# A change to a kernel

A Trainium2 kernel in Tile. Each change is traced through the code before it is run; then its result is given, and at the end why.

## The inputs

From the reference program:

~~~python
D_MODEL = 1024
BATCH = 1
SEQ = 1024
DEPTH = 1
CTX_LEN = 256
GRID_W = 64
N_HEADS = 16
N_KV_HEADS = 4
GROUP = N_HEADS // N_KV_HEADS
HEAD_DIM = D_MODEL // N_HEADS
ATTN_WIDTH = N_HEADS * HEAD_DIM
KV_WIDTH = N_KV_HEADS * HEAD_DIM
WINDOW = 128
Q_BLOCK = 128
ROPE_BASE = 10000.0
CONV_WIDTH = D_MODEL
CONV_SIZE = 3
N_EXPERTS = 16
EXPERT_FF = D_MODEL
CAPACITY_FACTOR = 2
N_MOD = 6
IN_WIDTH = ATTN_WIDTH + 2 * KV_WIDTH + 3 * CONV_WIDTH + 2 * D_MODEL
EPS = 1e-6
NEG_INF = -1e30
kernel_name = "hybrid_gated_swa_shortconv_ecmoe_dit"
_drawn_inputs = setup_inputs
def setup_inputs(seed: int = 0) -> dict:
    key = jax.random.key(seed)
    ks = jax.random.split(key, 20)
    f32 = jnp.float32
    def nrm(k, shape, scale):
        return jax.random.normal(k, shape, f32) * scale
    return {
        'x': nrm(ks[0], (BATCH, SEQ, D_MODEL), 1.0),
        'c': nrm(ks[1], (BATCH, D_MODEL), 1.0),
        'ctx': nrm(ks[2], (BATCH, CTX_LEN, D_MODEL), 1.0),
        'c_ctx': nrm(ks[3], (D_MODEL,), 1.0),
        'w_mod': nrm(ks[4], (DEPTH, D_MODEL, N_MOD * D_MODEL), 0.5 * D_MODEL ** -0.5),
        'b_mod': nrm(ks[5], (DEPTH, N_MOD * D_MODEL), 0.02),
        'norm1_g': 1.0 + nrm(ks[6], (DEPTH, D_MODEL), 0.02),
        'w_in': nrm(ks[7], (DEPTH, D_MODEL, IN_WIDTH), D_MODEL ** -0.5),
        'attn_sink': nrm(ks[8], (DEPTH, N_KV_HEADS, GROUP), 0.5),
        'conv_w': nrm(ks[9], (DEPTH, CONV_SIZE, CONV_WIDTH), CONV_SIZE ** -0.5),
        'w_proj_attn': nrm(ks[10], (DEPTH, ATTN_WIDTH, D_MODEL), ATTN_WIDTH ** -0.5),
        'w_proj_conv': nrm(ks[11], (DEPTH, CONV_WIDTH, D_MODEL), CONV_WIDTH ** -0.5),
        'w_out': nrm(ks[12], (DEPTH, D_MODEL, D_MODEL), D_MODEL ** -0.5),
        'norm2_g': 1.0 + nrm(ks[13], (DEPTH, D_MODEL), 0.02),
        'w_router': nrm(ks[14], (DEPTH, D_MODEL, N_EXPERTS), D_MODEL ** -0.5),
        'w_exp_gate': nrm(ks[15], (DEPTH, N_EXPERTS, D_MODEL, EXPERT_FF), D_MODEL ** -0.5),
        'w_exp_up': nrm(ks[16], (DEPTH, N_EXPERTS, D_MODEL, EXPERT_FF), D_MODEL ** -0.5),
        'w_exp_down': nrm(ks[17], (DEPTH, N_EXPERTS, EXPERT_FF, D_MODEL), EXPERT_FF ** -0.5),
        'final_norm_g': 1.0 + nrm(ks[18], (D_MODEL,), 0.02),
    }
def setup_inputs(seed=0):
    import zlib
    import numpy as np
    out = dict(_drawn_inputs(seed))
    spreads = {}
    factors = {'ctx': 15.206,
     'b_mod': 2.909,
     'norm1_g': 6.835,
     'attn_sink': 8.0,
     'norm2_g': 43.393,
     'final_norm_g': 8.52,
     'c_ctx': 4.507}
    for name, (base, spread) in spreads.items():
        noise = np.random.default_rng([zlib.crc32(name.encode()), seed]).standard_normal(out[name].shape)
        drawn = base * np.exp(spread * noise) if base else spread * noise
        out[name] = jnp.asarray(drawn.astype(out[name].dtype))
    for name, factor in factors.items():
        out[name] = (out[name] * factor).astype(out[name].dtype)
    return out
~~~

## The kernel

This version passes the check below. Parts that the changes do not touch are left out, as marked.

~~~python
from contextlib import ExitStack, nullcontext
import concourse.bass as bass
import concourse.tile as tile
from concourse import mybir
from concourse._compat import with_exitstack
from concourse.masks import make_identity
F32 = mybir.dt.float32
FR = mybir.dt.float32r
BF = mybir.dt.bfloat16
I32 = mybir.dt.int32
AF = mybir.ActivationFunctionType
OP = mybir.AluOpType
PSUM = bass.MemoryType.PSUM
DRAM = bass.MemoryType.DRAM
T, D, L = 1024, 1024, 256
NT, NK = T // 128, D // 128
H, G, HD = 16, 4, 64
# ... lines 18 to 22 left out
def hybrid_layer(ctx, tc, x, c, cx, c_ctx, w_mod, b_mod, norm1_g, w_in, attn_sink, conv_w,
                 w_pa, w_pc, w_out, norm2_g, w_router, w_g, w_u, w_d, final_g,
# ... lines 25 to 37 left out
    consts = ctx.enter_context(tc.tile_pool(name="consts", bufs=1))
    ps = ctx.enter_context(tc.tile_pool(name="ps", bufs=1, space=PSUM))
    dram = ctx.enter_context(tc.tile_pool(name="dram", bufs=1, space=DRAM))
    wide = ExitStack()
    def new_wide():
        wide.close()
        return wide.enter_context(tc.tile_pool(name="wide", bufs=1, space=PSUM, side="right", reuse_waits="tile"))
    psa = new_wide()
    def psA():
        return psa.tile([128, 1024], F32, name="psA", bufs=2)
    def psT():
        return ps.tile([128, 512], F32, name="psT", bufs=2)
    banks = ExitStack()
    def new_banks():
        banks.close()
        return banks.enter_context(tc.tile_pool(name="banks", bufs=1, space=PSUM, reuse_waits="tile"))
    def one_tile():
        return new_banks().tile([128, 1024], F32, name="pair")
    def two_tiles():
        pool = new_banks()
        return [lambda n=n: pool.tile([128, 512], F32, name=n) for n in ("psB", "psF")]
    psB, psF = two_tiles()
    qd = dram.tile([G, NT, 128, 512], F32, name="qd")
    kd = dram.tile([G, 128, 2, T + L], F32, name="kd")
# ... lines 62 to 67 stand in the diff
    yd = dram.tile([NK, 128, T], F32, name="yd")
    sums = [dram.tile([4, NK // 2, 128, 512], F32, name=f"sums{i}") for i in range(2)]
    xd = dram.tile([4, 2, 128, 4, 512], F32, name="xd")
    mc_cm = tc.tile_pool(name="mc", bufs=1)
    mc = mc_cm.__enter__()
    stage_cm = tc.tile_pool(name="stage", bufs=1)
    stage = stage_cm.__enter__()
    hx_cm = tc.tile_pool(name="hx", bufs=1)
    hxp = hx_cm.__enter__()
    for kh, th in ((0, 0), (1, 1), (0, 1), (1, 0)):
        for hl in range(2):
            hxp.tile([128, 4, 512], F32, name=f"x{hl}{kh}{th}")
    X = {}
    xc_cm = tc.tile_pool(name="xc", bufs=1, side="right")
    xcp = xc_cm.__enter__()
    qk_cm = tc.tile_pool(name="qk", bufs=1, side="right", reuse_waits="tile")
    qk = qk_cm.__enter__()
    xts, wms = {}, {}
    def x_dma(t):
        if t < 4:
            if t % 2 == 0:
                xts[t] = hxp.tile([128, 2, D], F32, name=("x011", "x111")[t // 2])
                xts[t], xts[t + 1] = xts[t][:, 0], xts[t][:, 1]
        elif t < 6:
            xts[t] = qk.tile([128, D], F32, name=("v2", "t2")[t - 4])
        elif t < NT:
            if t == 6:
                xts[6] = xcp.tile([128, 2, D], F32, name="hcl")
                xts[6], xts[7] = xts[6][:, 0], xts[6][:, 1]
        else:
            xts[t] = xcp.tile([128, D], F32, name="xt", bufs=2)
# ... lines 99 to 101 left out
    def mod_load(n):
# ... lines 103 to 107 left out
        for part in ((slice(0, 4), slice(4, 8)) if n == 0 else (slice(0, 8),)):
            nc.sync.dma_start(out=wms[n][:, part], in_=src[:, part])
    crow = xcp.tile([16, 128], F32, name="crow")
    rows = stage.tile([48, 128], F32, name="gs", bufs=2)
    bm = b_mod.rearrange("o (j k p) -> (o j k) p", p=128, k=8)
# ... lines 113 to 132 left out
    prow = psT()
# ... lines 134 to 149 left out
    onehot = consts.tile([128, 4], F32, name="onehot")
    jsh = mc.tile([128, 10], I32, name="jsh")
    ksh = mc.tile([128, 8], F32, name="ksh")
    def small_tables():
# ... lines 154 to 157 left out
        prow = psT()
        nc.tensor.transpose(prow[:, 0:48], rows, ident[0:48, 0:48])
        nc.vector.tensor_copy(out=cols[:, 24:48], in_=prow[:, 24:48])
        nc.vector.tensor_scalar(nsink, sink, -1.0, None, op0=OP.mult)
        nc.vector.memset(ones, 1.0)
        for i in range(3):
            nc.vector.tensor_scalar(onehot[:, i:i + 1], ones, float(i == 1), None, op0=OP.mult)
    def first_cols():
        prow = psT()
# ... lines 167 to 181 left out
    hch = xcp.tile([128, NK, L], FR, name="hch")
    hcl = xcp.tile([128, NK, L], FR, name="hcl")
# ... lines 184 to 190 left out
    def norm_sum(t):
        xn = xts[t]
        junk = psA() if t < 4 else qk.tile([128, D], F32, name="t1", bufs=2)
        nc.scalar.activation(out=junk, in_=xn, func=AF.Square, accum_out=ss[:, t:t + 1])
        nc.vector.tensor_scalar(ss[:, t:t + 1], ss[:, t:t + 1], 1.0 / D, EPS, op0=OP.mult, op1=OP.add)
        nc.gpsimd.tensor_tensor(out=rr[:, t:t + 1], in0=ss[:, t:t + 1], in1=nhalf[:, 0:1], op=OP.pow)
    def norm_mult(t):
        nc.vector.tensor_scalar(xts[t], xts[t], rr[:, t:t + 1], None, op0=OP.mult)
# ... lines 199 to 207 left out
    def mod_mult(n, h):
# ... lines 209 to 211 left out
        wh, wl = mws.pop((n, h))
# ... lines 213 to 216 left out
    def mod_take(jb):
        mr = xcp.tile([4, 512], F32, name="mr")
        nc.vector.tensor_copy(out=mr, in_=mps.pop(jb))
# ... lines 220 to 225 left out
    def mod_cols(jb, pc):
# ... lines 227 to 233 left out
        nc.vector.tensor_tensor(out=mA[:, k2], in0=mA[:, k2], in1=bc(cols[:, 16 + jb * 2:18 + jb * 2]), op=OP.mult)
        nc.vector.tensor_tensor(out=mS[:, k2], in0=ms[:, 0], in1=bc(cols[:, jb * 2:2 + jb * 2]), op=OP.add)
    def turn_cols(ts, k):
        pt = psT()
# ... lines 238 to 240 left out
    def modulate(pt, k, dh, dl, s):
        mt = qk.tile([128, 512], F32, name="ks", bufs=2)[:, 0:pt.shape[-1]]
        A, S = mA[:, k, s:s + 1], mS[:, k, s:s + 1]
        nc.scalar.activation(out=dh, in_=pt, func=AF.Identity, scale=A, bias=S)
        if k % 2:
            nc.scalar.activation(out=mt, in_=pt, func=AF.Identity, scale=A, bias=S)
        else:
            nc.vector.tensor_scalar(mt, pt, A, S, op0=OP.mult, op1=OP.add)
        nc.vector.tensor_tensor(out=dl, in0=mt, in1=dh.bitcast(F32), op=OP.subtract)
    def modulate_part(pt, k, hf):
        if k % 4 == 0:
            for hl in range(2):
                X[hl, k // 4, hf] = hxp.tile([128, 4, 512], FR, name=f"x{hl}{k // 4}{hf}")
        modulate(pt, k, X[0, k // 4, hf][:, k % 4], X[1, k // 4, hf][:, k % 4], 0)
# ... lines 255 to 261 left out
    def gate_half(blk, half, st):
        if half == 1 and blk + 1 < 2 * NK:
            gate_load(blk + 1)
        wh, wl = st[blk]
        pf = psB() if "alone" in st and half == 1 else psF()
        ts = slice(half * 512, half * 512 + 512)
        for k in range(NK):
            mm3(wh[:, k], wl[:, k], [(pf, X[0, k // 4, half][:, k % 4], X[1, k // 4, half][:, k % 4])],
                first=(k == 0), last=(k == NK - 1))
            if k < NK - 1:
                yield
        gs = stage.tile([128, 512], F32, name="gs", bufs=2)
        nc.scalar.copy(out=gs, in_=pf)
        nc.sync.dma_start(out=gd[blk // 8, blk % 8, :, ts], in_=gs)
        yield
    def filler():
        for n in range(2 * 2 * NK):
            yield from gate_half(n // 2, n % 2 ^ (n // 2 == 2 * NK - 1), gst)
    fill = filler()
    def pour(n):
        for _ in range(n):
            next(fill, None)
# ... lines 284 to 296 left out
    for jb in range(4):
        wraw.append(wpart_load(KV0, jb))
# ... lines 299 to 307 left out
    def rope_pair(pv, nh, t0):
# ... lines 309 to 311 left out
        nc.vector.tensor_tensor(out=t1, in0=pv, in1=cosb[:, t0:t0 + 2, None, :].to_broadcast([128, 2, nh, HD]),
                                op=OP.mult)
        pr = pv.rearrange("p t h (a s f) -> p t h a s f", a=2, s=2)
        t2r = t2.rearrange("p t h (a s f) -> p t h a s f", a=2, s=2)
        for s in range(2):
            for t in range(2):
                nc.vector.tensor_tensor(out=t2r[:, t, :, :, s], in0=pr[:, t, :, :, 1 - s],
                                        in1=sinb[:, t0 + t, None, :, s].to_broadcast([128, nh, 2, 16]), op=OP.mult)
# ... lines 320 to 334 left out
    def kv_post(pa, ci, t0):
# ... lines 336 to 355 left out
        for t in range(2):
            for hl, kx in ((0, kh), (1, kl)):
                pt = psT().bitcast(FR)
                for g in range(G):
                    nc.tensor.transpose(pt[:, g * 128:(g + 1) * 128], kx[:, t, g].rearrange("p a d -> p (a d)"), identr)
                ks = qk.tile([128, G, 128], FR, name="ks", bufs=2)
                eng = nc.vector.tensor_copy if hl else nc.scalar.copy
                eng(out=ks, in_=pt.bitcast(F32).rearrange("p (g b) -> p g b", g=G))
                nc.scalar.dma_start(out=kd[:, :, hl, (kc + t) * 128:(kc + t + 1) * 128].rearrange("g p f -> p g f"),
                                    in_=ks.bitcast(F32))
    def q_post(pa, qg, t0):
# ... lines 367 to 370 left out
        for t in range(2):
            for gg in range(2):
                pt = psT().bitcast(FR)
# ... lines 374 to 376 left out
                qs = qk.tile([128, 512], FR, name="ks",bufs=2) if gg else qk.tile([128, 512], FR, name="qs", bufs=2)
                eng = nc.vector.tensor_copy if gg else nc.scalar.copy
                eng(out=qs, in_=pt.bitcast(F32))
                nc.scalar.dma_start(out=qd[qg * 2 + gg, t0 + t], in_=qs.bitcast(F32))
    wg = []
    acc = [acc_pair(psA()), acc_pair(psA())]
    def step(k, pairs):
        for a in pairs:
            for t in range(2):
                nat_part(acc[a][:, t], wg, hx(0), hx(1), 2 * a + t, k)
    with tc.manual_schedule(engines={mybir.EngineType.PE, mybir.EngineType.DVE, mybir.EngineType.Activation}):
# ... lines 388 to 443 left out
        acc.append(acc_pair(one_tile()))
        for k in range(NK):
            modulate_part(pts[k], k, 1)
            if k + 2 < NK:
                pts.append(turn_cols(range(4, NT), k + 2))
# ... lines 449 to 452 left out
    kv_post(acc[0], 0, 0)
    todo = [(KV0, hx(0), hx(1), 6, kv_post, 0), (KV0, hc(hch), hc(hcl), 0, kv_post, 1)]
    for qg in range(2):
        for t0 in range(0, NT, 2):
            todo.append((qg * 512, hx(0), hx(1), t0, q_post, qg))
    wc0 = KV0
    lates = [lambda: kv_post(acc[1], 0, 2), lambda: kv_post(acc[2], 0, 4)]
    for n, (c0, ah, al, t0, post, arg) in enumerate(todo):
# ... lines 461 to 471 left out
        if n == 0:
            lates.pop(0)()
        lates.pop(0)()
# ... lines 475 to 481 left out
        lates.append(lambda p=post, pa=pa, a=arg, t=t0: p(pa, a, t))
    late = lates.pop()
    late()
    pour(16)
    qk_cm.__exit__(None, None, None)
    xc_cm.__exit__(None, None, None)
    at_cm = tc.tile_pool(name="at", bufs=1, side="right", reuse_waits="tile")
    at = at_cm.__enter__()
    class Unit:
        def __init__(self, g, i):
# ... lines 492 to 498 left out
            self.q2 = at.tile([128, 512], FR, name="q2", bufs=4)
            (nc.sync if g or i > 1 else nc.gpsimd).dma_start(out=self.q2.bitcast(F32), in_=qd[g, i])
            if i == 0 and g > 0:
                self.load_v(g)
            self.l4 = at.tile([128, 4], F32, name="l4", bufs=4)
            self.nm4 = at.tile([128, 4], F32, name="nm4", bufs=4)
            self.pr = []
            self.th = {}
            self.po = None
        def load_k(self, g):
            kvt[g] = (at.tile([128, 2, T + L], FR, name="k2t", bufs=2), at.tile([128, 10, 128], FR, name="v2t", bufs=2))
            (nc.sync if g else nc.gpsimd).dma_start(out=kvt[g][0].bitcast(F32), in_=kd[g])
        def load_v(self, g):
            nc.sync.dma_start(out=kvt[g][1].bitcast(F32), in_=vd[g])
        def scores(self, h):
            n, g = self.n, self.g
            mo = {0: 1, NT - 1: 5}.get(self.i, 0)
            sp = psA()
            lq = self.q2[:, h * 128:(h + 1) * 128]
# ... lines 518 to 530 stand in the diff
            es = at.tile([128, 4], F32, name="es", bufs=2)
            l4 = self.l4
            nc.vector.tensor_tensor(out=es, in0=sink[:, self.g * 4:self.g * 4 + 4], in1=self.nm4, op=OP.add)
            nc.scalar.activation(out=es, in_=es, func=AF.Exp)
            nc.vector.tensor_tensor(out=l4, in0=l4, in1=es, op=OP.add)
            nc.vector.reciprocal(out=l4, in_=l4)
            for h in range(4):
                nc.gpsimd.tensor_scalar(self.pr[h], self.pr[h], l4[:, h:h + 1], 1.0, op0=OP.mult, op1=OP.mult)
        def turn(self, ci):
            pt = psT()
            for h in range(4):
                nc.tensor.transpose(pt[:, h * 128:(h + 1) * 128], self.pr[h][:, ci * 128:(ci + 1) * 128], ident)
            th = at.tile([128, 512], FR, name="th", bufs=3)
            tl = at.tile([128, 512], FR, name="tl", bufs=3)
            nc.scalar.copy(out=th, in_=pt)
            nc.vector.tensor_tensor(out=tl, in0=pt, in1=th.bitcast(F32), op=OP.subtract)
            self.th[ci] = (th, tl)
        def values(self, ci):
            if ci == 0:
                self.po = psB()
            th, tl = self.th.pop(ci)
            last = len(self.chunks) - 1
            nc.tensor.matmul(self.po, lhsT=self.v2t[:, self.chunks[ci]], rhs=th, start=(ci == 0), stop=False)
# ... lines 554 to 565 stand in the diff
        add, sub = ((lambda o, a, b, op=op: nc.gpsimd.tensor_tensor(out=o, in0=a, in1=b, op=op)) for op in (OP.add, OP.subtract))
        r = [raw_tile(), raw_tile()]
        t1, t2, t3, t4 = r[0][:, 0:512], r[0][:, 512:1024], r[1][:, 0:512], r[1][:, 512:1024]
        sub(t1, part(0, 0, 1), part(0, 0, 0))
        sub(t2, part(1, 0, 1), part(1, 0, 0))
        add(t1, t1, t2)
        yield
        sub(t3, part(0, 1, 1), part(0, 0, 1))
        sub(t4, part(1, 1, 1), part(1, 0, 1))
        add(t3, t3, t4)
        yield
        sub(t2, part(0, 1, 1), t1)
        add(t2, t2, part(1, 1, 1))
        sub(t4, part(0, 1, 0), t2)
        add(t4, t4, part(1, 1, 0))
        yield
        for n in range(2):
            hi = stage.tile([128, 2, 512], FR, name="whi", bufs=2)
            lo = stage.tile([128, 2, 512], FR, name="wlo", bufs=2)
            rv = r[n].rearrange("p (a b) -> p a b", a=2)
            nc.scalar.copy(out=hi, in_=rv)
            nc.vector.tensor_tensor(out=lo, in0=rv, in1=hi.bitcast(F32), op=OP.subtract)
            for hl, v in ((0, hi), (1, lo)):
                nc.sync.dma_start(out=xd[n * 2:n * 2 + 2, hl, :, ks].rearrange("n p f -> p n f"), in_=v.bitcast(F32))
    def sums_of(eng, which, ks, p11, p12, p21, p22):
        for o_, a, b in ((p11, p12, p11), (p12, p22, p12), (p22, p22, p11), (p21, p21, p22)):
            eng.tensor_tensor(out=o_, in0=a, in1=b, op=OP.subtract)
# ... lines 593 to 650 stand in the diff
    msk = at.tile([128, 9, 128], F32, name="msk")
    nc.gpsimd.dma_start(out=msk, in_=masks)
    units.append(Unit(*order[1]))
    units[0].load_v(0)
    for u in units:
        for h in range(4):
            u.scores(h)
# ... lines 658 to 663 stand in the diff
        units.append(nxt)
        nch = len(cur.chunks)
        for s in range(nch + 1):
            if s < nch:
                cur.turn(s)
            if nxt and s < 4:
                nxt.scores(s)
                if s == 3:
# ... lines 672 to 682 stand in the diff
    mp = mp_cm.__enter__()
    def mp_slot(i):
        return mp.tile([128, 1024], F32, name=f"mp{i}")
    tx_cm = tc.tile_pool(name="tx", bufs=1, side="right", reuse_waits="tile")
    tx = tx_cm.__enter__()
    gst["alone"] = True
    for n, nm in ((0, "t1"), (2, "t3"), (3, "t4"), (1, "t2")):
        X[nm] = [tx.tile([128, 4, 512], FR, name=f"{nm}{hl}") for hl in range(2)]
        for hl in range(2):
            nc.sync.dma_start(out=X[nm][hl].bitcast(F32), in_=xd[n, hl])
            pour(3)
    pour(1000)
    banks.close()
    wide.close()
    psB, psF = two_tiles()
    psa = new_wide()
    def spread_row(dst, src):
        nc.sync.dma_start(out=dst[0:1], in_=src)
        for hf in range(2):
            hs = slice(hf * 512, hf * 512 + 512)
            pt = psT()
# ... lines 704 to 716 left out
    tmpp = tmp_cm.__enter__()
    tt = nc.vector.tensor_tensor
    cols3 = [(w_in, c0 + m * 128) for m in range(4) for c0 in (C0, U0, B0)]
    cols3 += [(w, m * 128) for w in (w_pa, w_pc) for m in range(4)]
    NP = len(cols3)
    k0, k1 = slice(0, 4), slice(4, 8)
    def split2(src, hi, lo):
        nc.scalar.copy(out=hi, in_=src)
        tt(out=lo, in0=src, in1=hi.bitcast(F32), op=OP.subtract)
        return hi, lo
    def split_big(src):
        return split2(src, *[stage.tile([128, 8, 128], FR, name=nm, bufs=2) for nm in ("whi", "wlo")])
    class Pair:
# ... lines 730 to 735 left out
        def sums13(self):
            r0, r1 = self.r
            self.sa = raw_tile().rearrange("p (a b) -> p a b", a=8)
            tt(out=self.sa[:, k0], in0=r1[:, k0], in1=r1[:, k1], op=OP.add)
            tt(out=self.sa[:, k1], in0=r0[:, k0], in1=r1[:, k0], op=OP.subtract)
# ... lines 741 to 744 left out
        def sums24(self):
            r0, r1 = self.r
            tt(out=r1[:, k0], in0=self.sa[:, k0], in1=r0[:, k0], op=OP.subtract)
            tt(out=r1[:, k1], in0=r0[:, k1], in1=r1[:, k0], op=OP.subtract)
# ... lines 749 to 752 left out
        def banks(self):
            self.b = [psT(), psT(), psB(), psF()] if self.n % 2 else [psa.tile([128, 512], F32, name=f"w{c}") for c in range(4)]
# ... lines 755 to 759 left out
        def quad(self, q):
            b = self.b
            i, hs, p, u = ((0, h1, b[0], self.u2), (1, h0, b[1], self.u2), (1, h1, self.p57, self.u2), (0, h0, b[3], None))[q]
            if self.kind == 0:
                if q == 0:
                    st["cs"] = [mp_slot(0), mp_slot(1)]
                o_ = st["cs"][i][:, hs]
                if u is None:
                    nc.scalar.copy(out=o_, in_=p)
                else:
                    tt(out=o_, in0=p, in1=u, op=OP.add)
                return
            if self.kind < 3:
                o_ = st["cs" if self.kind == 1 else "y"][i][:, hs]
            else:
                o_ = mps[self.m + 4 * i][:, hs]
            if u is not None:
                v = self.v[q % 2] if self.n == NP - 1 else tmp()
                tt(out=v, in0=p, in1=u, op=OP.add)
                p = v
                if self.n == 11:
                    later.append((q, o_, p))
                    return
                if self.kind < 4 and self.n >= 10:
                    nc.gpsimd.tensor_tensor(out=o_, in0=p, in1=o_, op=OP.mult)
                    self.y_out(q)
                    return
            if self.kind == 4:
                v = p if u is not None else self.v[q % 2] if self.n == NP - 1 else tmp()
                tt(out=v, in0=p, in1=self.sig[q], op=OP.mult)
                tt(out=o_, in0=o_, in1=v, op=OP.add)
                return
            tt(out=o_, in0=p, in1=o_, op=OP.mult)
            self.y_out(q)
        def y_out(self, q):
            if self.kind == 2 and q > 1:
                i = 3 - q
                nc.sync.dma_start(out=yd[self.m + 4 * i], in_=st["y"][i])
                if q == 3:
                    st["ys"] = (1, self.m, *[st["y"][a][:, b] for a in range(2) for b in (h0, h1)])
        def conv(self, i, part):
            if part == 0:
                if i == 0:
                    st["y"] = [mp_slot(2), mp_slot(3)]
                self.cw = [cols[:, 24 + s * 8 + self.m + 4 * i:25 + s * 8 + self.m + 4 * i] for s in range(3)]
            z, o_, cw = st["cs"][i], st["y"][i], self.cw
            if part == 0:
                nc.scalar.activation(out=o_, in_=z, func=AF.Copy, scale=cw[1])
                nc.vector.scalar_tensor_tensor(out=o_[:, 1:], in0=z[:, :-1], scalar=cw[0], in1=o_[:, 1:], op0=OP.mult, op1=OP.add)
            else:
                nc.vector.scalar_tensor_tensor(out=o_[:, :-1], in0=z[:, 1:], scalar=cw[2], in1=o_[:, :-1], op0=OP.mult, op1=OP.add)
# ... lines 811 to 822 left out
    def o_late(ks):
        st["o"] = o_rows(ks, mp_slot(7), [stage.tile([128, 512], F32, name="gs", bufs=2) for th in range(2)])
    takes = (("t1", (tx, "t1")), ("t3", (tx, "t3")), ("b11", (0, 0)), ("b22", (1, 1)), ("t4", (tx, "t4")), ("t2", (tx, "t2")), ("b21", (1, 0)))
    opsets = [{nm: X[nm] for nm in ("t1", "t2", "t3", "t4")}, {}, {}]
    for kh, th in ((0, 0), (1, 0), (1, 1)):
        opsets[0][f"b{kh + 1}{th + 1}"] = [X[hl, kh, th] for hl in range(2)]
    def op_load(which, j):
        nm, at_ = takes[j]
        if nm[0] == "t":
            hi, lo = (tx.tile([128, 4, 512], FR, name=f"{nm}{hl}") for hl in range(2))
            src = sums[which][("t1", "t3", "t2", "t4").index(nm)].rearrange("k p f -> p k f")
        else:
            kh, th = at_
            hi, lo = (hxp.tile([128, 4, 512], FR, name=f"x{hl}{kh}{th}") for hl in range(2))
            ts = slice(th * 512, th * 512 + 512)
            if which:
                src = yd[kh * 4:kh * 4 + 4, :, ts].rearrange("k p f -> p k f")
            else:
                src = od[kh * 512:kh * 512 + 512, ts].rearrange("(k p) f -> p k f", p=128)
        nc.sync.dma_start(out=lo.bitcast(F32), in_=src)
        opsets[which + 1][nm] = [hi, lo]
    def op_split(which, j):
# ... lines 845 to 848 left out
        for eng, ks in parts:
            nc.scalar.copy(out=hi[:, ks], in_=lo[:, ks].bitcast(F32))
            eng.tensor_tensor(out=lo[:, ks], in0=lo[:, ks].bitcast(F32), in1=hi[:, ks].bitcast(F32), op=OP.subtract)
    st, prev, later = {}, None, []
    def late_mults():
        for q, o_, p in later:
            nc.gpsimd.tensor_tensor(out=o_, in0=p, in1=o_, op=OP.mult)
        prev.y_out(2)
        prev.y_out(3)
    mps = [None] * NK
    turn = {}
    def at_turn(n, slot, f):
        turn.setdefault(n * 7 + slot, []).append(f)
    for which, n in ((0, 12), (1, 16)):
        for j in range(7):
            at_turn(n - 1, j + 1, lambda which=which, j=j: op_load(which, j))
            at_turn(n - 1, j + (5 if (which, j) == (0, 2) else 4), lambda which=which, j=j: op_split(which, j))
# ... lines 866 to 871 stand in the diff
        at_turn(0, b + 3, lambda: sums_out(*st["o"]))
    at_turn(12, 5, late_mults)
    def gate_rows(p):
        for i in range(2):
            m = p + 4 * i
            mps[m] = mp_slot((0, 4, 2, 6)[p] + i)
            nc.sync.dma_start(out=mps[m], in_=gd[0, m])
    def gate_sigmoid(p):
        for i in range(2):
            nc.scalar.activation(out=mps[p + 4 * i], in_=mps[p + 4 * i], func=AF.Sigmoid)
    for p in range(4):
        at_turn(12 + p, 1, lambda p=p: gate_rows(p))
        at_turn(12 + p, 5, lambda p=p: gate_sigmoid(p))
    rtc = stage.tile([128, 2, NK], F32, name="rtc")
    wr = stage.tile([128, NK, E], F32, name="wr")
    wrg = stage.tile([128, NK, 2, E], FR, name="wrg")
    bb = stage.tile([128, E], F32, name="bb")
    def router_load():
        nc.sync.dma_start(out=wr, in_=w_router.rearrange("(k p) e -> p k e", p=128))
        nc.sync.dma_start(out=rtc, in_=rowd[1:3].rearrange("j (k p) -> p j k", p=128))
    at_turn(13, 2, router_load)
    wo_raw = []
    def wo_load(j, t):
        k = KO[j]
        nc.sync.dma_start(out=t, in_=w_out[k * 128:(k + 1) * 128])
        wo_raw.append(t)
    woh, wol = [None] * NK, [None] * NK
    def out_weight(j):
# ... lines 900 to 903 left out
        tt(out=wol[k], in0=wo_raw[j], in1=woh[k].bitcast(F32), op=OP.subtract)
# ... lines 905 to 910 left out
    at_turn(NP - 1, 2, lambda: wo_load(2, stage.tile([128, 1024], F32, name="whi", bufs=2)))
    for j in range(3):
        at_turn(NP - 1, 3 + j, lambda j=j: early_weight(j))
    KO = (0, 4, 1, 5, 2, 6, 3, 7)
    in_order = tc.manual_schedule(engines={mybir.EngineType.PE, mybir.EngineType.DVE, mybir.EngineType.Activation,
                                           mybir.EngineType.Pool, mybir.EngineType.SP})
    in_order.__enter__()
# ... lines 918 to 920 left out
    for n in range(NP):
# ... lines 922 to 926 left out
        for slot in range(7):
# ... lines 928 to 945 left out
            elif slot == 1:
# ... lines 947 to 950 left out
                tt(out=cur.p57, in0=cur.b[1], in1=cur.s5, op=OP.add)
            elif slot == 2:
# ... lines 953 to 963 left out
            elif slot == 3:
# ... lines 965 to 967 left out
            elif slot == 4:
# ... lines 969 to 977 left out
            elif slot == 5:
# ... lines 979 to 981 left out
                if not last:
                    cur.u2 = tmp()
                    tt(out=cur.u2, in0=cur.b[2], in1=cur.s1, op=OP.add)
            elif slot == 6:
                if nxt:
                    nxt.sums24()
            for f in turn.pop(n * 7 + slot, ()):
                f()
        prev, cur = cur, nxt
    assert not turn
    tmp_cm.__exit__(None, None, None)
    tx_cm.__exit__(None, None, None)
    me_cm = tc.tile_pool(name="me", bufs=1, side="right", reuse_waits="tile")
    mep = me_cm.__enter__()
# ... lines 996 to 999 left out
    def merged_lo(m, qs):
        for q in qs:
            tt(out=ml[q][m // 4][:, m % 4], in0=mps[m][:, q * 256:(q + 1) * 256], in1=mh[q][m // 4][:, m % 4].bitcast(F32),
# ... lines 1003 to 1017 left out
    tt(out=prev.u2, in0=prev.b[2], in1=prev.s1, op=OP.add)
# ... lines 1019 to 1028 left out
    rp = rp_cm.__enter__()
    g1r = stage.tile([128, 1024], F32, name="wlo", bufs=2)
    bcast_row(g1r, rowd[0:1])
    sh2r = stage.tile([128, 1024], F32, name="whi", bufs=2)
    g2nr = stage.tile([128, 1024], F32, name="whi", bufs=2)
    bcast_row(sh2r, rowd[1:2])
    bcast_row(g2nr, rowd[2:3])
# ... lines 1036 to 1041 left out
    ro = ro_cm.__enter__()
# ... lines 1043 to 1050 left out
    def out_proj(t, js, pa, cs=halves):
        ts = slice((t % 2) * 128, (t % 2) * 128 + 128)
        for j in js:
            k = KO[j]
            for a, ws in ((mh, (woh, wol)), (ml, (woh,))):
                for w in ws:
# ... lines 1057 to 1063 left out
    def residual(x1t, pa, cs=slice(0, 1024)):
        nc.vector.tensor_tensor(out=pa[:, cs], in0=pa[:, cs], in1=g1r[:, cs], op=OP.mult)
        nc.vector.tensor_tensor(out=x1t[:, cs], in0=x1t[:, cs], in1=pa[:, cs], op=OP.add)
    def square(t, x1t, pa, cs, acc):
        nc.scalar.activation(out=pa[:, cs], in_=x1t[:, cs], func=AF.Square, accum_out=acc)
    def norm(t):
        nc.vector.tensor_scalar(ss2[:, t:t + 1], ss2[:, t:t + 1], 1.0 / D, EPS, op0=OP.mult, op1=OP.add)
# ... lines 1071 to 1073 left out
    def normed(t, x1t):
        nc.vector.scalar_tensor_tensor(out=x1t, in0=x1t, scalar=r2[:, t:t + 1], in1=g2nr, op0=OP.mult, op1=OP.mult)
        nc.gpsimd.tensor_tensor(out=x1t, in0=x1t, in1=sh2r, op=OP.add)
        nc.gpsimd.dma_start(out=hd[t * 128:(t + 1) * 128], in_=x1t)
    def turn_x1(x1t, k0, kn):
        pt = psT()[:, 0:kn * 128]
        for j in range(kn):
            nc.tensor.transpose(pt[:, j * 128:(j + 1) * 128], x1t[:, (k0 + j) * 128:(k0 + j + 1) * 128], ident)
        eng = nc.scalar.copy if k0 % 8 == 0 else nc.vector.tensor_copy
        xT = stage.tile([128, 4, 128], F32, name="gs", bufs=2)
        eng(out=xT[:, 0:kn], in_=pt.rearrange("p (a b) -> p a b", a=kn))
        return [xT[:, j] for j in range(kn)]
    def turn_split(x1t):
        lo = stage.tile([128, NK, 128], FR, name="wlo", bufs=2)
        xT = []
        for kk in (slice(0, 4), slice(4, 8)):
            pt = psT()
# ... lines 1091 to 1099 left out
    def logits(xT):
        pl = psT()[0:2 * E, 0:128]
# ... lines 1102 to 1107 left out
    def route_turned(t, lT):
        pl = psT()[:, 0:2 * E]
        nc.tensor.transpose(pl, lT, ident[0:2 * E, 0:2 * E])
        route(t, pl)
    def route_mm(xT, pl, ks):
        for k in ks:
            nc.tensor.matmul(pl, lhsT=xT[k], rhs=wr[:, k], start=(k == 0), stop=(k == NK - 1))
    def route(t, pl):
        sm = ro.tile([128, 2], F32, name="sm", bufs=2)
        lg = ro.tile([128, E], F32, name="lg", bufs=2)
        nc.vector.scalar_tensor_tensor(out=lg, in0=pl[:, 0:E], scalar=r2[:, t:t + 1], in1=bb, op0=OP.mult, op1=OP.add)
        if t < NT - 1:
            nc.vector.scalar_tensor_tensor(out=lg, in0=pl[:, E:2 * E], scalar=r2[:, t:t + 1], in1=lg, op0=OP.mult, op1=OP.add)
        nc.vector.tensor_reduce(out=sm[:, 0:1], in_=lg, axis=mybir.AxisListType.X, op=OP.max, negate=True)
        nc.scalar.activation(out=lg, in_=lg, func=AF.Exp, bias=sm[:, 0:1], accum_out=sm[:, 1:2])
        nc.vector.reciprocal(out=sm[:, 1:2], in_=sm[:, 1:2])
        rep = ro.tile([128, E, 8], F32, name="rep", bufs=2)
        nc.vector.tensor_scalar(rep, lg[:, :, None].to_broadcast([128, E, 8]), sm[:, 1:2], None, op0=OP.mult)
        nc.vector.tensor_copy(out=aff[:, t], in_=rep[:, :, 0])
        reps[t] = rep
    def repeat(t):
        ts = slice(t * 128, (t + 1) * 128)
        nc.tensor.transpose(pair[:, ts], reps.pop(t).rearrange("p e j -> p (e j)"), ident)
# ... lines 1131 to 1133 left out
    def router_row():
        pl = psT()
# ... lines 1136 to 1139 left out
        nc.vector.tensor_tensor(out=wr, in0=wr, in1=rtc[:, 1, :, None].to_broadcast([128, NK, E]), op=OP.mult)
# ... lines 1141 to 1143 left out
    def router_spread(bc):
        pl = psT()
# ... lines 1146 to 1182 left out
    for t in range(2, NT - 1):
# ... lines 1184 to 1187 left out
        if t == 2:
            in_order.__exit__(None, None, None)
        with tc.manual_schedule(engines={mybir.EngineType.PE, mybir.EngineType.DVE, mybir.EngineType.Activation}):
            if t == 2:
# ... lines 1192 to 1196 left out
                normed(0, xs.pop(0))
# ... lines 1198 to 1209 left out
            normed(t - 1, xs.pop(t - 1))
# ... lines 1211 to 1217 left out
    pas = [psa.tile([128, 512 if n < 2 else 1024], F32, name=f"part{n}")[:, 0:parts[n].stop - parts[n].start] for n in (2, 0, 1)]
    pas = pas[1:] + pas[:1]
    def part(n, js):
        ts = slice((t % 2) * 128, (t % 2) * 128 + 128)
        for j in js:
            k = KO[j]
            for a, ws in ((mh, (woh, wol)), (ml, (woh,))):
                for w in ws:
                    nc.tensor.matmul(pas[n], lhsT=a[t // 2][k // 4][:, k % 4, ts], rhs=w[k][:, parts[n]],
                                     start=(j == 0 and a is mh and w is woh), stop=(j == NK - 1 and a is ml))
    def residual_part(n):
        cs, pa = parts[n], pas[n]
        nc.vector.tensor_tensor(out=pa, in0=pa, in1=g1r[:, cs], op=OP.mult)
# ... lines 1231 to 1234 left out
    with tc.manual_schedule(engines={mybir.EngineType.PE, mybir.EngineType.DVE, mybir.EngineType.Activation}):
        part(0, range(0, 5))
        repeat(t - 2)
        xT = turn_split(xs[t - 1])
        part(0, range(5, NK))
        residual_part(0)
        part(1, range(2))
        lT = logits(xT)
        part(1, range(2, 4))
        route_turned(t - 1, lT)
        square_part(0)
        normed(t - 1, xs.pop(t - 1))
        part(1, range(4, NK))
# ... lines 1248 to 1250 left out
        part(2, range(3))
        pl = psT()[:, 0:E]
# ... lines 1253 to 1256 left out
        part(2, range(3, 6))
        xT += turn_x1(x1t, 4, 7 - 4)
        nc.vector.tensor_tensor(out=sst, in0=ssp[:, 0:1], in1=ssp[:, 1:2], op=OP.add)
        nc.vector.tensor_scalar(sst, sst, 1.0 / D, EPS, op0=OP.mult, op1=OP.add)
        part(2, range(6, NK))
# ... lines 1262 to 1265 left out
        nc.vector.scalar_tensor_tensor(out=sst, in0=ssp[:, 2:3], scalar=1.0 / D, in1=sst, op0=OP.mult, op1=OP.add)
# ... lines 1267 to 1272 left out
    nc.scalar.activation(out=hx2, in_=x1t, func=AF.Copy, scale=r2[:, t:t + 1])
    nc.gpsimd.tensor_tensor(out=hx2, in0=hx2, in1=g2nr, op=OP.mult)
    nc.gpsimd.tensor_tensor(out=hx2, in0=hx2, in1=sh2r, op=OP.add)
    nc.gpsimd.dma_start(out=hd[t * 128:(t + 1) * 128], in_=hx2)
    hx_cm.__exit__(None, None, None)
    stage_cm.__exit__(None, None, None)
    mo_cm = tc.tile_pool(name="mo", bufs=1, reuse_waits="tile")
    mo = mo_cm.__enter__()
    for nm, shape in (("xeh", [128, NK, 128]), ("xel", [128, NK, 128])):
        mo.tile(shape, FR, name=nm)
# ... lines 1283 to 1287 left out
    early = ring[:22] + [(mo, nm) for nm in ("hhh", "hhl")] + ring[22:]
# ... lines 1289 to 1291 left out
    mats.append((w_d, E - 1))
    loaded = []
    def load_unit(eng):
        n = unit_no[0]
        unit_no[0] += 1
        pool, nm = early[n] if n < len(early) else ring[(n - len(early)) % len(ring)]
        raw = pool.tile([128, 1024], F32, name=nm)
        (w, e), k = mats[n // NK], n % NK
        eng.dma_start(out=raw, in_=w[e][k * 128:k * 128 + 128])
        loaded.append(raw)
    split_no = [0]
    def wunit():
        if not loaded:
            load_unit(nc.sync)
        raw = loaded.pop(0)
        split_no[0] += 1
        hi = mo.tile([128, 1024], FR, name="part", bufs=8)
        lo = mo.tile([128, 1024], FR, name="part", bufs=8)
        nc.scalar.copy(out=hi, in_=raw)
        eng = nc.gpsimd if split_no[0] <= 3 else nc.vector
        eng.tensor_tensor(out=lo, in0=raw, in1=hi.bitcast(F32), op=OP.subtract)
# ... lines 1313 to 1417 left out
    def transpose_split(src, n):
        h_ = mo.tile([128, NK, 128], FR, name=n + "h", bufs=1)
        l_ = mo.tile([128, NK, 128], FR, name=n + "l", bufs=1)
        for kk in range(2):
# ... lines 1422 to 1425 left out
            ks = slice(kk * 4, kk * 4 + 4)
# ... lines 1427 to 1488 left out
    hh, _ = gate_up(0, lambda: [pick([e]) for e in range(2, 4)])
    first.__exit__(None, None, None)
    turn_x(1)
    for e in range(E):
        prev = hh
        if e + 1 < E:
            if e + 2 < E:
                fetch(e + 2)
            hh, tt = gate_up(e + 1, lambda: transpose_split(prev, "hh"))
# ... lines 1498 to 1501 left out
        else:
            tt = transpose_split(prev, "hh")
# ... lines 1504 to 1506 left out
        if e == E - 2:
            identb = mo.tile([128, 128], BF, name="part", bufs=8)
            nc.scalar.copy(out=identb, in_=ident)
            oneh = one_hot(E - 1)
            po = psT().bitcast(BF)
# ... lines 1512 to 1523 left out
    yt = [mo.tile([128, 1024], FR, name="part", bufs=8) for _ in range(2)]
# ... lines 1525 to 1539 left out
        o_ = mo.tile([128, 1024], F32, name="part", bufs=8)
# ... lines 1541 to 1561 left out
def _tables():
    import numpy as np
    row = np.repeat(np.arange(T // 64, dtype=np.float32), 64)
# ... lines 1565 to 1591 left out
def kernel(**inputs):
# ... lines 1593 to 1599 left out
    for name, a in [(n, inputs[n]) for n in _INS] + list(zip(_TABS, _tables())):
        a = _np.ascontiguousarray(a)
        arrays[f"in_{name}_dram"] = a
        args.append(nc.dram_tensor(f"in_{name}_dram", a.shape, _mybir.dt.from_np(a.dtype), kind="ExternalInput").ap())
    for i, (shape, dtype) in enumerate(_OUTS):
        dt = _mybir.dt.from_np(_np.dtype(dtype))
        args.append(nc.dram_tensor(f"out_{i}_dram", shape, dt, kind="ExternalOutput").ap())
# ... lines 1607 to 1611 left out
~~~

## The check

Each version is built for the chip and then run in the instruction-level simulator with its race detector on. The run must end, and the outputs must be finite and agree with the reference within bounds. A version can fail by a data race, a semaphore race, a deadlock, NaN or inf, wrong values, a read of memory that it has not written, or a refusal by the build. The simulator fills memory that was never written with NaN and refuses most reads of bytes that still belong to an earlier tile. Tile gives a tile its slot at its first write; tiles of one tag take their slots in the order in which the code first writes them, while other ready work may be reordered; a deadlock over slots is found when the kernel is built. The race detector takes semaphore waits and drains, with what follows from them, as order. Queue order serves between TensorE's matmuls and transposes, except in the row-tile case below; on another engine it does not order a compute instruction's write after an earlier compute instruction's read, whatever the distance. It also counts as data races, when nothing orders them, two engines on one PSUM bank and 32-partition quadrant, reads included; two matmuls from different row tiles of one tiling mode into one bank and quadrant; and two Pool instructions in which different Q7 cores both read or both write the same 16 partitions, the cores being counted from each operand's start partition. A wait on an engine's compute instruction covers its earlier compute instructions. Most reads of SBUF or PSUM bytes last written under another tensor's name are refused, padding included.

## Change 1, to the kernel above

~~~diff
--- before.py
+++ after.py
@@ -62,6 +62,7 @@
     vd = dram.tile([G, 128, 10, 128], F32, name="vd")
     od = dram.tile([H * HD, T], F32, name="od")
     rowd = dram.tile([4, D], F32, name="rowd")
+    rowp = dram.tile([4, 128, D], F32, name="rowp")
     hd = dram.tile([T, D], F32, name="hd")
     md = dram.tile([T, D], F32, name="md")
     gd = dram.tile([2, NK, 128, T], F32, name="gd")
@@ -518,13 +519,12 @@
             for (o, k0, kn) in ((512 - n, self.js[0] * 128, n), (512, T, L)):
                 nc.tensor.matmul(sp[:, o:o + kn], lhsT=lq, rhs=self.k2t[:, 0, k0:k0 + kn], start=True, stop=False)
                 nc.tensor.matmul(sp[:, o:o + kn], lhsT=lq, rhs=self.k2t[:, 1, k0:k0 + kn], start=False, stop=True)
-            sn = at.tile([128, 640], F32, name="sn", bufs=3)[:, 0:n + L]
+            p = at.tile([128, 640], F32, name="p", bufs=12)[:, 0:n + L]
             nc.vector.tensor_tensor_reduce(
-                out=sn, in0=sp[:, 512 - n:768],
+                out=p, in0=sp[:, 512 - n:768],
                 in1=msk.rearrange("p a b -> p (a b)")[:, mo * 128:mo * 128 + n + L], op0=OP.add, op1=OP.min,
                 scale=-0.125, scalar=nsink[:, g * 4 + h:g * 4 + h + 1], accum_out=self.nm4[:, h:h + 1])
-            p = at.tile([128, 640], F32, name="p", bufs=12)[:, 0:n + L]
-            nc.scalar.activation(out=p, in_=sn, func=AF.Exp, scale=-1.0, bias=self.nm4[:, h:h + 1],
+            nc.scalar.activation(out=p, in_=p, func=AF.Exp, scale=-1.0, bias=self.nm4[:, h:h + 1],
                                  accum_out=self.l4[:, h:h + 1])
             self.pr.append(p)
         def normalise(self):
@@ -554,12 +554,11 @@
             nc.tensor.matmul(self.po, lhsT=self.v2t[:, self.chunks[ci]], rhs=tl, start=False, stop=(ci == last))
             if ci == last:
                 g, i, po = self.g, self.i, self.po
-                ot = at.tile([64, 512], F32, name="ot", bufs=2)
-                oo = at.tile([64, 512], F32, name="oo", bufs=2)
+                ot = at.tile([64, 512], F32, name="ot", bufs=3)
                 nc.scalar.copy(out=ot, in_=po[64:128])
-                nc.vector.tensor_tensor(out=oo, in0=po[0:64], in1=ot, op=OP.add)
+                nc.vector.tensor_tensor(out=ot, in0=po[0:64], in1=ot, op=OP.add)
                 nc.sync.dma_start(out=od[g * 256:(g + 1) * 256, i * 128:(i + 1) * 128].rearrange("(h d) q -> d h q", h=4),
-                                  in_=oo.rearrange("d (h q) -> d h q", h=4))
+                                  in_=ot.rearrange("d (h q) -> d h q", h=4))
     def x_sums(ks):
         def part(hl, kh, th):
             return X[hl, kh, th].bitcast(F32)[:, ks]
@@ -593,58 +592,52 @@
     def sums_out(which, ks, p11, p12, p21, p22):
         for n, p in enumerate((p11, p12, p22, p21)):
             nc.sync.dma_start(out=sums[which][n, ks], in_=p)
-    def o_rows(ks, p1, p2):
-        nc.sync.dma_start(out=p1, in_=od[ks * 128:(ks + 1) * 128])
+    def o_rows(ks, p1, p2, eng=nc.sync):
+        eng.dma_start(out=p1, in_=od[ks * 128:(ks + 1) * 128])
         for th in range(2):
-            nc.sync.dma_start(out=p2[th], in_=od[512 + ks * 128:512 + (ks + 1) * 128, th * 512:th * 512 + 512])
+            eng.dma_start(out=p2[th], in_=od[512 + ks * 128:512 + (ks + 1) * 128, th * 512:th * 512 + 512])
         return 0, ks, p1[:, 0:512], p1[:, 512:1024], *p2
     os_cm = tc.tile_pool(name="os", bufs=1)
     osp = os_cm.__enter__()
     def mod_row(n):
         part = n + 2
-        acc = osp.tile([128, 1024], F32, name="o1")
         def load(k):
-            w = osp.tile([128, 1024], F32, name="o2")
+            w = osp.tile([128, 1024], F32, name="w", bufs=2)
             nc.gpsimd.dma_start(out=w, in_=w_mod[k * 128:(k + 1) * 128, part * 1024:part * 1024 + 1024])
-            return w
-        w = load(0)
-        yield
+            ws.append(w)
+        if n == 0:
+            load(0)
+            load(1)
+            yield
+        acc = osp.tile([128, 1024], F32, name="acc", bufs=2)
         for k in range(NK):
+            w = ws.pop(0)
             nc.gpsimd.tensor_scalar(w if k else acc, w, sf[:, 0, k:k + 1], 1.0, op0=OP.mult, op1=OP.mult)
             if k:
                 nc.gpsimd.tensor_tensor(out=acc, in0=w, in1=acc, op=OP.add)
-            if k < NK - 1:
-                w = load(k + 1)
-                yield
-        small = osp.tile([128, 1024], F32, name="o2")
-        br, nr = small[0:2, 0:512], small[0:2, 512:1024]
-        nc.gpsimd.dma_start(out=br, in_=b_mod[:, part * 1024:part * 1024 + 1024].rearrange("o (h f) -> (o h) f", h=2))
-        if part == 4:
-            nc.gpsimd.dma_start(out=nr, in_=norm2_g.rearrange("o (h f) -> (o h) f", h=2))
-        yield
-        pf = psT()[0:2]
-        for hf in range(2):
-            nc.tensor.matmul(pf, lhsT=onehot[:, 1 - hf:3 - hf], rhs=acc[:, hf * 512:hf * 512 + 512], start=(hf == 0), stop=(hf == 1))
-        nc.vector.tensor_tensor(out=br, in0=pf, in1=br, op=OP.add)
-        if part == 4:
-            nc.vector.scalar_tensor_tensor(out=br, in0=br, scalar=1.0, in1=nr, op0=OP.add, op1=OP.mult)
-        nc.sync.dma_start(out=rowd[n].rearrange("(h f) -> h f", h=2), in_=br)
-        yield
+            if k == NK - 1:
+                nc.gpsimd.dma_start(out=rowp[n], in_=acc)
+            if k < NK - 2:
+                load(k + 2)
+            elif n < 3:
+                part = n + 3
+                load(k + 2 - NK)
+            yield
+    ws = []
     def pool_work():
         for n in range(4):
             yield from mod_row(n)
         for ks in range(4):
             yield from x_sums(ks)
-        for ks in range(2):
-            yield from o_sums(ks)
     def o_sums(ks):
-        o1, o2 = (osp.tile([128, 2, 512], F32, name=f"o{a}") for a in (1, 2))
-        o = o_rows(ks, o1.rearrange("p a b -> p (a b)"), [o2[:, 0], o2[:, 1]])
+        o1, o2 = (osp.tile([128, 2, 512], F32, name=nm, bufs=2) for nm in ("acc", "w"))
+        o = o_rows(ks, o1.rearrange("p a b -> p (a b)"), [o2[:, 0], o2[:, 1]], nc.gpsimd)
         yield
         sums_of(nc.gpsimd, *o)
         sums_out(*o)
         yield
     pool_left = pool_work()
+    o_left = (None for ks in range(2) for _ in o_sums(ks))
     kvt = {}
     order = [(g, i) for g in range(G) for i in range(NT)]
     units = [Unit(*order[0])]
@@ -658,6 +651,8 @@
             pour(1)
         u.normalise()
     del gst["alone"]
+    pool_order = tc.manual_schedule(engines={mybir.EngineType.Pool})
+    pool_order.__enter__()
     for n in range(len(order)):
         cur = units.pop(0)
         nxt = Unit(*order[n + 2]) if n + 2 < len(order) else None
@@ -672,11 +667,11 @@
                     nxt.normalise()
             pour(1)
             if s in (1, 4):
-                next(pool_left, None)
+                next(pool_left if n < 25 else o_left, None)
             if s > 0:
                 cur.values(s - 1)
-    for _ in pool_left:
-        pass
+    assert next(pool_left, True) and next(o_left, True)
+    pool_order.__exit__(None, None, None)
     at_cm.__exit__(None, None, None)
     os_cm.__exit__(None, None, None)
     mp_cm = tc.tile_pool(name="mp", bufs=1, side="right", reuse_waits="tile")
@@ -866,6 +861,29 @@
     for m in range(4):
         at_turn(3 * m + 4, 2, lambda: sums_of(nc.vector, *st["ys"]))
         at_turn(3 * m + 4, 5, lambda: sums_out(*st["ys"]))
+    def row_load(n):
+        acc, small = mp_slot(4), mp_slot(5)
+        br, nr = small[0:2, 0:512], small[0:2, 512:1024]
+        nc.sync.dma_start(out=acc, in_=rowp[n])
+        nc.sync.dma_start(out=br, in_=b_mod[:, (n + 2) * 1024:(n + 3) * 1024].rearrange("o (h f) -> (o h) f", h=2))
+        if n == 2:
+            nc.sync.dma_start(out=nr, in_=norm2_g.rearrange("o (h f) -> (o h) f", h=2))
+        st["row"] = n, acc, br, nr
+    def row_total():
+        n, acc, br, nr = st["row"]
+        pf = psT()[0:2]
+        for hf in range(2):
+            nc.tensor.matmul(pf, lhsT=onehot[:, 1 - hf:3 - hf], rhs=acc[:, hf * 512:hf * 512 + 512], start=(hf == 0), stop=(hf == 1))
+        tt(out=br, in0=pf, in1=br, op=OP.add)
+        if n == 2:
+            nc.vector.scalar_tensor_tensor(out=br, in0=br, scalar=1.0, in1=nr, op0=OP.add, op1=OP.mult)
+    def row_out():
+        n, acc, br, nr = st["row"]
+        nc.sync.dma_start(out=rowd[n].rearrange("(h f) -> h f", h=2), in_=br)
+    for n in range(4):
+        at_turn(2 * n, 3, lambda n=n: row_load(n))
+        at_turn(2 * n + 2, 2, row_total)
+        at_turn(2 * n + 2, 5, row_out)
     for ks, b in ((2, 17), (3, 38)):
         at_turn(0, b - 5, lambda ks=ks: o_late(ks))
         at_turn(0, b, lambda: sums_of(nc.vector, *st["o"]))
~~~

### Trace

1. Diff in order.
 - New DRAM tile `rowp` [4, 128, D].
 - `scores`: tag "sn" (3 × 2560 B) goes; the reduce writes `p` and the Exp runs in place on `p`.
 - `values`: "oo" goes, "ot" goes from 2 to 3 buffers, and the add runs in place.
 - `o_rows` takes a DMA engine.
 - `mod_row`: tags "o1"/"o2" become "acc" and "w" (2 buffers each); the partial rows go to `rowp[n]`; bias, matmul and `rowd` store leave.
 - `o_sums` uses "acc"/"w" and loads on gpsimd; `o_left` is a separate generator.
 - The unit loop is under a Pool manual schedule, with an assert at its end.
 - `row_load`, `row_total`, `row_out` are hung on `at_turn` cells, using mp4, mp5, one psT tile and `st["row"]`.

2. `scores`. Does "p" still have room, now that DVE writes it first? Unit n+2 writes its four tiles while units n and n+1 hold eight, so 12 buffers suffice; the slots come from unit n-1, whose `turn` transposes stand earlier in the code. The Exp reads `p` and bias `nm4` after the DVE writes, a tracked dependency. Each element is read and rewritten at its own address, so nothing is lost.

3. `values`. `nc.scalar.copy(out=ot, in_=po[64:128])` fills all of `ot` before DVE reads it as `in1`. DVE has one PSUM input (`po[0:64]`) and one SBUF input, within the limit of one PSUM tensor input that the Trainium skill states under PSUM. The output DMA follows the add.

4. Space. Right side: -7680 (sn), -4096 (oo), +2048 (ot) = -9728 B. Left side "os": two 4096 B tiles become four, +8192 B. The total falls by 1536 B, so what fitted still fits.

5. `mod_row` by hand. At n=0, `load(0)`, `load(1)`, yield. k=0: `ws.pop(0)` gives w0, acc = w0·sf, then `load(2)` takes w0's slot, whose last reader is already written. k=5 loads 7. k=6: `part = n + 3` rebinds the closure's variable, and `load(0)` fetches the next row's weights; k=7 stores `rowp[n]` and loads 1. At n=3 neither branch loads, and `ws` ends empty. `acc` of n reuses the slot of n-2, whose store is earlier. All Pool operands span 128 partitions, so each core keeps to its own partitions.

6. Counts for the assert. Chunks are 4 or 5 per unit, so s=1 and s=4 both occur. Calls with n<25: 50. Yields: 1 + 4·8 = 33, plus 4·3 = 12 from `x_sums`, so 45; call 46 ends the generator. `o_left`: 4 yields, 14 calls. Both `next(..., True)` give True and the assert holds.

7. Does `o_sums` read `od` too early? ks=0 and 1 read rows 0..255 and 512..767, groups 0 and 2. Group 2 ends at unit 23, and `o_left` starts at n=25, so every store is earlier in the code and tracked. Pool order follows code order here, in which each slot's old readers come first.

8. mp4 and mp5 in turns 0 to 8. `st["cs"]` uses 0 and 1, `st["y"]` 2 and 3, `o_late` 7, and `gate_rows` reaches 4 and 5 only at turn 13. No printed user collides. `row_total`'s psT tile depends on where the previous odd pair's quads are emitted; those lines are left out.

9. `st["row"]` by hand. The cells are `at_turn(2 * n, 3, ... row_load(n))`, `at_turn(2 * n + 2, 2, row_total)`, `at_turn(2 * n + 2, 5, row_out)`.
 - (0,3): load row 0, st = row 0.
 - (2,2): total of row 0, in row 0's `br`.
 - (2,3): `row_load(1)` sets `st["row"] = n, acc, br, nr` to row 1.
 - (2,5): `row_out` reads `st["row"]`, which is row 1. It writes `rowd[1]` from row 1's bare bias.
 - (4,2) totals row 1; (4,3) loads row 2; (4,5) writes `rowd[2]` from a bare bias.
 - (6,5) writes `rowd[3]` from a bare bias; (8,2) and (8,5) write `rowd[3]` correctly.
 Could the cells run in another order? `for slot in range(7)` with `turn.pop(n * 7 + slot, ())` runs 2, 3, 5 in that order. Nothing captures the old tuple: `row_out` takes no argument.

10. Consequence. `rowd[0]` is never stored. The only printed store to `rowd` is in `row_out`, because `mod_row`'s own `nc.sync.dma_start(out=rowd[n]...)` was removed. Later `bcast_row(g1r, rowd[0:1])` reads that row, the attention gate. Rows 1 and 2 hold only `b_mod` values: finite and wrong, and read earlier by `router_load` at turn 13.

11. Is there a slot deadlock at mp5 instead? `row_load(1)` rewrites mp5 after row 0's last actual use, the add at (2,2), since `row_out` never touches the old tile. So the build has no cycle from this.

12. Ranking. The wrong rows 1 and 2 would only show in the final comparison. The read of `rowd[0]` happens on every schedule, on bytes that nothing wrote. The forecast is a refusal or failure at the read of never-written DRAM, with NaN as the other face of the same fault.

Verdict before the run: it reads memory that it has not written, or goes out of bounds (chance of passing: 3 in 100).

### Result

The version produced NaN or inf.

~~~text
NonfiniteError: rowd_73 has 131072 nan elements, 100%
~~~

## Trying a fix

Step 9 found it. The 131072 elements of `rowd_73` are 128 × 1024, the size of row `rowd[0:1]` spread into `g1r`, all NaN. A repair can keep `st["row"]` and mp5's tile until `row_out`; moving only `row_load` behind it supplies both.

~~~diff
--- before.py
+++ after.py
@@ -882,5 +882,5 @@
         nc.sync.dma_start(out=rowd[n].rearrange("(h f) -> h f", h=2), in_=br)
     for n in range(4):
-        at_turn(2 * n, 3, lambda n=n: row_load(n))
+        at_turn(2 * n, 6, lambda n=n: row_load(n))
         at_turn(2 * n + 2, 2, row_total)
         at_turn(2 * n + 2, 5, row_out)
~~~

Each turn 2, 4, 6 now runs total at slot 2, store at slot 5 and next load at slot 6, so all four rows reach `rowd` by turn 8, before `router_load` at turn 13. The mp4 and mp5 rewrites follow their last readers in code order, also on SP. No bytes are added. The remaining risk is the psT tile of `row_total`, whose neighbours are partly left out, and any fault in the new Pool schedule that the NaN hid. Chance of passing: 85 in 100.

The patched version passed the check.

The run confirms that storing each total before the next load leaves no fault for the check to find; the patched version was not run on a chip. The patch cures the fault. From turn 2 on, a row's load now comes after the previous row's store in the SP queue. `row_out` could have moved instead, to slot 2 behind `row_total`.

## Why change 1 failed

The deciding rule comes from the code: the cells run in ascending turn and slot, and `row_total` and `row_out` read `st["row"]` when they run, not when they are hung on the cell. So `row_out` at (2,5) found the tuple that `row_load(1)` had set at (2,3).

Before the change these lines were safe because `mod_row` kept `acc`, `br` and `nr` as local names of one generator and stored `rowd[n]` itself, before the next row's generator began.

A chip would be harmed too: row 0 would be unwritten DRAM, and rows 1 and 2 the bias without the product.

The trace in hindsight. The cause was reached, though not the reported form. Step 9 decided it by running the cells by hand; step 10 followed it to the missing store of `rowd[0]` and its reader. Recounting gives the same values: -9728 + 8192 = -1536 B, 45 yields against 50 calls, 4 against 14.

Step 12 found the right bytes but put "a refusal or failure at the read of never-written DRAM" first, with NaN as the other face, and the verdict named a read of unwritten memory; the run reported NaN.

Step 6 rested on left-out lines for "Chunks are 4 or 5 per unit", and step 8 left the psT order open. The patched version keeps both places, so its pass settles them for the check only. The wrong rows 1 to 3 that step 9 foresaw at turns 2, 4 and 6 come from the same slip; row 3 alone was put right at turn 8, and the one edit mends the others.

To carry over. When work is cut into scheduled stages that hand over through one shared variable, list the slots of a middle turn and check that the stage which sets the variable for the next item comes after the last stage that reads it for this one. Otherwise each item needs a variable, and tiles, of its own.
